# A change to a kernel

A Trainium2 kernel in raw Bass. Each change is traced through the code before it is run; then its result is given, and at the end why.

## The inputs

From the reference program:

~~~python
D_MODEL = 1024
BATCH = 1
SEQ = 256
DEPTH = 2
CHUNK = 64
Q_BLOCK = 128
NORM_EPS = 1e-6
D_RNN = D_MODEL
LRU_BLOCKS = 16
LRU_BLOCK_DIM = D_RNN // LRU_BLOCKS
CONV_WIDTH = 4
LRU_C = 8.0
DIFF_HEADS = 8
DIFF_HEAD_DIM = D_MODEL // DIFF_HEADS // 2
DIFF_WIDTH = DIFF_HEADS * 2 * DIFF_HEAD_DIM
SWA_Q_HEADS = 16
SWA_KV_HEADS = 2
SWA_HEAD_DIM = 64
SWA_GROUP = SWA_Q_HEADS // SWA_KV_HEADS
WINDOW = 128
WINDOW_CHUNKS = WINDOW // CHUNK
REL_BUCKETS = 32
REL_MAX_DISTANCE = 1024
N_ATTN_HEADS = DIFF_HEADS + SWA_Q_HEADS
N_BRANCHES = 3
PEER_HEADS = 8
PEER_N_KEYS = 128
PEER_N_EXPERTS = PEER_N_KEYS * PEER_N_KEYS
PEER_TOPK = 16
PEER_D_KEY = 256
PEER_HALF = PEER_D_KEY // 2
PEER_BLOCK = 128
SPLITS = (D_RNN, D_RNN, DIFF_WIDTH, DIFF_WIDTH, DIFF_WIDTH,
          SWA_Q_HEADS * SWA_HEAD_DIM, SWA_KV_HEADS * SWA_HEAD_DIM, SWA_KV_HEADS * SWA_HEAD_DIM)
D_IN_PROJ = sum(SPLITS)
kernel_name = "hybrid_lru_diffattn_swa_peer_block"
~~~

The reference program's inputs, by name, type and shape:

~~~text
x: float32 [1, 256, 1024]
rel_bias: float32 [32, 24]
final_norm_g: float32 [1024]
norm_mix_g: float32 [2, 1024]
w_in: float32 [2, 1024, 6400]
conv_w: float32 [2, 4, 1024]
conv_b: float32 [2, 1024]
lru_wx: float32 [2, 16, 64, 64]
lru_bx: float32 [2, 16, 64]
lru_wa: float32 [2, 16, 64, 64]
lru_ba: float32 [2, 16, 64]
lru_a_param: float32 [2, 1024]
diff_lambda: float32 [2, 4, 64]
diff_subln_g: float32 [2, 128]
swa_sinks: float32 [2, 16]
w_gate: float32 [2, 1024, 3072]
b_gate: float32 [2, 3072]
w_branch: float32 [2, 3, 1024, 1024]
w_out: float32 [2, 1024, 1024]
norm_ffn_g: float32 [2, 1024]
peer_wq: float32 [2, 1024, 2048]
peer_subkeys: float32 [2, 8, 2, 128, 128]
peer_u: float32 [2, 16384, 1024]
peer_v: float32 [2, 16384, 1024]
~~~

## The kernel

This version passes the check below. Parts that the changes do not touch are left out, as marked.

~~~python
import concourse.bass as bass
from concourse import mybir
from contextlib import ExitStack
import numpy as np
F32 = mybir.dt.float32
F32R = mybir.dt.float32r
U32 = mybir.dt.uint32
I32 = mybir.dt.int32
BF16 = mybir.dt.bfloat16
ALU = mybir.AluOpType
ACT = mybir.ActivationFunctionType
AX = mybir.AxisListType.X
P = 128
DEPTH = 2
SEQ = 256
D = 1024
DC = D // P
TT = SEQ // P
# ... lines 19 to 22 left out
N_OWN = 32
# ... lines 24 to 26 left out
KEYS = 128
# ... lines 28 to 35 left out
N_OUT = 8
N_WQ = 16
N_U = KEYS
N_V = KEYS
T_LRUX, T_LRUG, T_DQ, T_DK, T_DV, T_SQ, T_SK, T_SV = 0, 8, 16, 24, 32, 40, 48, 49
MIX_BLOCKS = N_IN + N_GATE + N_BRANCH + N_OUT
PEER_BLOCKS = N_WQ + N_U + N_V
LAYER_PAIRS = (MIX_BLOCKS + PEER_BLOCKS) // 2
V_MIXG, V_CONVW, V_CONVB, V_BX, V_BA, V_APAR, V_BGATE, V_FFNG, V_SUBLN, N_VEC = 0, 8, 40, 48, 56, 64, 72, 96, 104, 105
C_ID, C_IOTA, C_ROW, C_LANE, N_CST, C_SQUARE, C_REP, N_CST_ALL = 0, 128, 256, 257, 258, 258, 1282, 1410
N_FEAT = 8
N_DENSE = SEQ - N_OWN
# ... lines 48 to 70 left out
        self.sem, self.base = sem, 0
class Place:
    first = 0
class Chain:
    def __init__(self, eng, sem):
        self.eng, self.sem = eng, sem
        self.base, self.turn, self.per, self.n = 0, None, 0, 0
# ... lines 78 to 85 left out
        self.base, self.turn, self.per, self.n = self.base + self.n, turn, per, 0
    def leave(self, turns):
        assert self.n == self.per, (self.n, self.per)
        self.base, self.turn, self.n = self.base + turns * self.per, None, 0
def blocks_loop(eng, first, count, body):
    fours = count // 4
    if fours:
        with eng.Fori(0, fours) as n:
            for i in range(4):
                body(n * 4 + i, n * 4 + (first + i), (first + i) % 4, n, i)
    for b in range(4 * fours, count):
        body(b, first + b, (first + b) % 4, None, b - 4 * fours)
def trunk(nc, stream, u_rows, ffn_g, vecs, cst, rel_bias, bucket_onehot, lam_consts, final_g, diff_lambda, sinks,
          lru_w, subkeys, x_in, out):
    top = ExitStack()
    def sb(stack, name, shape, dt=F32):
        return stack.enter_context(nc.sbuf_tensor(name, shape, dt))
    with top:
        def sem(name):
            return top.enter_context(nc.semaphore(name))
        flags, place = [], Place()
        def flag(name, mix=0, peer=0):
            f = Flag(sem(name))
            flags.append((f, mix, peer))
            return f
        def begin(layer, peer):
            place.first = layer * 2 * LAYER_PAIRS + (MIX_BLOCKS if peer else 0)
            for f, in_mix, in_peer in flags:
                f.base = layer * (in_mix + in_peer) + (in_mix if peer else 0)
        x = sb(top, "x", [P, TT, D])
        consts = sb(top, "consts", [P, N_CST])
        vecs_sb = sb(top, "vecs_sb", [P, DEPTH, N_VEC])
        raw = sb(top, "raw", [P, 2, 2, D])
        w_hi = sb(top, "w_hi", [P, 4, 512], F32R)
# ... lines 120 to 127 stand in the diff
        warm = sb(top, "warm", [P, 1])
        halfpow = sb(top, "halfpow", [P, 16])
        zeros = sb(top, "zeros", [P, 512])
        bank = [top.enter_context(nc.psum_tensor(f"bank{i}", [P, 512], F32)) for i in range(8)]
        ident = consts[:, C_ID:C_ID + P]
        iota = consts[:, C_IOTA:C_IOTA + P]
# ... lines 134 to 138 left out
        w_hi_done, w_parts, w_used = sem("w_hi_done"), sem("w_parts"), sem("w_used")
        s_act, s_dve, s_top = sem("s_act"), sem("s_dve"), sem("s_top")
        x_in_done = [sem(f"x_in{i}") for i in range(TT)]
        const_in, vec_in, rel_in, rel_mm, line_done, line_out, hankel_out = [sem(n) for n in ("const_in", "vec_in", "rel_in", "rel_mm", "line_done", "line_out", "hankel_out")]
        gain_in, out_done, stored = sem("gain_in"), sem("out_done"), sem("stored")
        up_read = flag("up_read", N_IN + N_GATE + N_BRANCH, N_WQ + N_U)
        a_hi_done, a_parts = flag("a_hi_done", N_OUT, N_V), flag("a_parts", N_OUT, N_V)
# ... lines 146 to 152 stand in the diff
        lru_xg, lru_exp, lru_u = flag("lru_xg", DC), flag("lru_exp", DC), flag("lru_u", DC)
        lru_sqrt, lru_done, lru_out = flag("lru_sqrt", DC), flag("lru_done", 1), flag("lru_out", DC)
        vt_done, vt_read = flag("vt_done", 1), flag("vt_read", 1)
        vn_read = flag("vn_read", 4)
        sk_turned = flag("sk_turned", 4 * 16)
        hank_in = [flag(f"hank_in{i}", 8 * 16) for i in range(2)]
# ... lines 159 to 168 left out
        cand_done, cand_in, cand_top = flag("cand_done", 0, N_ROUNDS), flag("cand_in", 0, TT * PEER_HEADS + N_ROUNDS), flag("cand_top", 0, TT * PEER_HEADS)
        soft_in, soft_out, routed = flag("soft_in", 0, N_ROUNDS), flag("soft_out", 0, N_ROUNDS), flag("routed", 0, 1)
        zeros_set, cleared = sem("zeros_set"), flag("cleared", 16 * 16)
        mass_done, scattered = flag("mass_done", 0, N_ROUNDS - 1), flag("scattered", 0, 16 * P)
        spread_in = [flag(f"spread_in{i}", 0, 8 * 16) for i in range(2)]
        spread_done = flag("spread_done", 0, 16)
        rt_done, picks_in = flag("rt_done", 0, 2), flag("picks_in", 0, 1)
        feat_done, feat_out, feat_in = flag("feat_done", 0, 1), flag("feat_out", 0, 16), flag("feat_in", 0, 2 * 16)
# ... lines 177 to 182 stand in the diff
        row_used, own_gelu = flag("row_used", 0, 2 * OWN_PICKS), flag("own_gelu", 0, 1)
        def load_pairs(sp, first, end):
            def load(p, slot):
                g = p + place.first // 2
                for o in range(2):
                    sp.wait_ge(w_parts, g * 4 + (2 * o + 2))
# ... lines 189 to 191 left out
            odd = (first + place.first // 2) % 2
# ... lines 193 to 201 left out
        def used(blk):
            return (blk + place.first) * 2 + 6
        def split_hi_half(act, b, r, k):
            blk, ring = b + place.first, (r + place.first) % 4
# ... lines 206 to 208 left out
            act.wait_ge(w_used, blk * 2 + (k + 1))
            act.activation(w_hi[:, (ring % 2) * 2 + k, :], raw[:, slot, sub, 512 * k:512 * k + 512], ACT.Copy).then_inc(w_hi_done, 1)
# ... lines 211 to 213 left out
        def split_half(dve, b, r, k):
            blk, ring = b + place.first, (r + place.first) % 4
# ... lines 216 to 218 left out
            dve.tensor_tensor(w_lo[:, q, :], raw[:, slot, sub, 512 * k:512 * k + 512], w_hi[:, q, :].bitcast(F32), ALU.subtract).then_inc(w_parts, 1)
# ... lines 220 to 222 left out
        def up_half(pe, b, ring, k, ps, rhs_hi, rhs_lo, gated=False):
# ... lines 224 to 226 left out
            pe.wait_ge(w_parts, (b + place.first) * 2 + (k + 9))
            for c in range(4):
                if gated:
                    pe.wait_ge(h_done.sem, h_done.base + 4 * k + c + 1)
                hi, lo = w_hi[:, q, P * c:P * c + P], w_lo[:, q, P * c:P * c + P]
                first, last = k == 0 and c == 0, k == 1 and c == 3
                pe.matmul(ps, hi, rhs_hi(4 * k + c), start=first, stop=False)
                pe.matmul(ps, hi, rhs_lo(4 * k + c), start=False, stop=False)
                ins = pe.matmul(ps, lo, rhs_hi(4 * k + c), start=False, stop=last)
            ins.then_inc(w_used, 1)
        def up_block(pe, b, ring, ps, rhs_hi, rhs_lo, gated=False):
            for k in range(2):
                up_half(pe, b, ring, k, ps, rhs_hi, rhs_lo, gated)
        def down_part(pe, ring, acc, t, k, first, last, cols):
            a, q = ring % 2, (ring % 2) * 2 + k
            hi, lo = a_hi[:, a, cols[t]], a_lo[:, a, cols[t]]
            ps = acc[2 * t + k][:, :]
            pe.matmul(ps, hi, w_hi[:, q, :], start=first, stop=False)
            pe.matmul(ps, hi, w_lo[:, q, :], start=False, stop=False)
            return pe.matmul(ps, lo, w_hi[:, q, :], start=False, stop=last)
        def down_block(pe, b, ring, k_blk, acc, first, cols):
            blk = b + place.first
            pe.wait_ge(a_parts.sem, k_blk + (a_parts.base + 1))
            for k in range(2):
                pe.wait_ge(w_parts, blk * 2 + (k + 9))
# ... lines 252 to 257 stand in the diff
            pe.wait_ge(w_parts, blk * 2 + 10)
            for t in range(TT):
                for k in range(2):
                    down_part(pe, ring, acc, t, k, False, True, cols).then_inc(acc_done.sem, 1)
            pe.wait_ge(acc_done.sem, acc_done.base + 2 * TT)
            pe.sem_inc(w_used, 2)
        def table_of(act, ch, func):
            ch(act.activation(warm[:], halfpow[:, 0:1], func))
        def wait_x(eng, start, t, k):
            if start:
                eng.wait_ge(x_in_done[t], 16)
            else:
                eng.wait_ge(x_done.sem, x_done.base - 2 * TT + 2 * t + k + 1)
        MIX_COLS = (slice(0, P), slice(P, 2 * P))
        PEER_COLS = (slice(P, 2 * P), slice(0, P))
        def norm_squares(act, start, junk):
            for t in range(TT):
                for k in range(2):
                    wait_x(act, start, t, k)
                    act.activation(junk[:, 4 * t + 2 * k:4 * t + 2 * k + 2, :].rearrange("p a b -> p (a b)"), x[:, t, 512 * k:512 * k + 512], ACT.Square, scale=1.0 / 32, accum_out=ss[:, t, k:k + 1]).then_inc(sq_done.sem, 1)
        def norm_rstd(dve, t):
            dve.wait_ge(sq_done.sem, sq_done.base + 2 * t + 2)
            dve.scalar_tensor_tensor(out=ms[:, t:t + 1], in0=ss[:, t, 0:1], scalar=EPS, in1=ss[:, t, 1:2], op0=ALU.add, op1=ALU.add).then_inc(ms_done.sem, 1)
            dve.wait_ge(rstd_done.sem, rstd_done.base + t + 1)
        def norm_pool(pool):
            for t in range(TT):
                pool.wait_ge(ms_done.sem, ms_done.base + t + 1)
                pool.tensor_tensor(rstd[:, t:t + 1], ms[:, t:t + 1], halfpow[:, 0:1], ALU.pow).then_inc(rstd_done.sem, 1)
        def norm_diag(dve, diag):
            for t in range(TT):
                norm_rstd(dve, t)
                dve.tensor_scalar(diag[:, t, :], ident, rstd[:, t:t + 1], None, ALU.mult).then_inc(diag_done.sem, 1)
        def norm_hi(act, gain):
            for c in range(DC):
                act.wait_ge(tp_done.sem, tp_done.base + c + 1)
                act.activation(h_hi[:, c, :], bank[2 + c % 6][:, 0:SEQ], ACT.Copy, scale=gain[:, c:c + 1]).then_inc(h_hi_done.sem, 1)
        def norm_lo(dve, gain):
            for c in range(DC):
# ... lines 296 to 298 left out
        def norm_pe(pe, diag, place_of):
# ... lines 300 to 308 left out
            for c in range(6, DC):
# ... lines 310 to 312 left out
        def part_hi(act, src, k, a, n=SEQ):
            act.activation(a_hi[:, a, SEQ - n:SEQ], src(k), ACT.Copy).then_inc(a_hi_done.sem, 1)
        def part_lo(dve, src, k, a, n=SEQ):
            dve.wait_ge(a_hi_done.sem, a_hi_done.base + k + 1)
            dve.tensor_tensor(a_lo[:, a, SEQ - n:SEQ], src(k), a_hi[:, a, SEQ - n:SEQ].bitcast(F32), ALU.subtract).then_inc(a_parts.sem, 1)
        def add_to_x(dve, acc):
            for t in range(TT):
                for k in range(2):
                    part = x[:, t, 512 * k:512 * k + 512]
                    dve.wait_ge(acc_done.sem, acc_done.base + 2 * t + k + 1)
                    dve.tensor_tensor(part, part, acc[2 * t + k][:, :], ALU.add).then_inc(x_done.sem, 1)
        def one(ap):
            return ap.rearrange("p o s -> p (o s)")
        with ExitStack() as part:
# ... lines 327 to 330 left out
            def start_sync(sp):
                sp.sem_inc(w_parts, 8)
# ... lines 333 to 352 left out
            def start_tensor(pe):
                pe.sem_inc(w_used, 4)
                pe.sem_inc(up_read.sem, 2)
                pe.sem_inc(lru_mm.sem, 2)
                pe.sem_inc(lru_sig.sem, 2)
                pe.sem_inc(g_done.sem, 2)
                pe.sem_inc(hot_act.sem, 2)
                pe.wait_ge(rel_in, 32)
                pe.matmul(bank[7][0:N_BIAS, 0:N_REL], rel_sb[:], onehot_sb[:], start=True, stop=True).then_inc(rel_mm, 1)
        with ExitStack() as part:
# ... lines 363 to 399 left out
            HALVES = [2 * B_AT] + [2 * B_AT + 3 * m - (m > 0) for m in range(1, 16)] + [2 * B_BR + 16, 2 * B_BR + 18]
            def PAIRS_SPLIT(m):
                return HALVES[m + 1] // 4 + 2
            def read_at(m, late):
                last = range(HALVES[m], HALVES[m] + 2) if late else range(HALVES[m - 1] + 2, HALVES[m]) if m else ()
                return [H // 2 for H in last if H % 2]
            OUTS = (T_LRUG, T_DQ, T_SQ)
            def mix_sync(sp, layer):
# ... lines 408 to 423 left out
                sp.wait_ge(lru_u.sem, lru_u.base + DC)
# ... lines 425 to 475 left out
            def mix_scalar(act, ch, layer):
# ... lines 477 to 484 left out
                act.wait_ge(w_used, used(0))
                act.activation(proj[:, 0, :], bank[0][:, 0:SEQ], ACT.Copy).then_inc(up_read.sem, 1)
                def project(first, count, func, bias):
                    def body(k, blk, ring, n, i):
                        split_hi(act, blk + 1, (ring + 1) % 4)
                        act.wait_ge(w_used, used(blk))
# ... lines 491 to 501 left out
                def read_proj(blk, ring):
                    act.wait_ge(w_used, used(blk))
                    act.activation(one(proj[:, bass.ds(blk, 1), :]), bank[ring % 2][:, 0:SEQ], ACT.Copy).then_inc(up_read.sem, 1)
# ... lines 505 to 529 left out
                for i in range(8):
# ... lines 531 to 534 left out
                    elif i < 4:
                        act.wait_ge(w_used, used(T_DV + 7))
                        for k in range(2):
                            t = i // 2
                            act.activation(v_nat[:, t, 512 * k:512 * k + 512], bank[4 + 2 * t + k][:, :], ACT.Copy).then_inc(vn_read.sem, 1)
                    read_proj(blk, i % 4)
                for b in (48, 49):
# ... lines 542 to 545 left out
                    act.wait_ge(w_used, used(b))
                    act.activation(proj[:, b, :], bank[b % 2][:, 0:SEQ], ACT.Copy).then_inc(up_read.sem, 1)
# ... lines 548 to 550 left out
                def read_gate(b):
                    g = b - N_IN
                    act.wait_ge(w_used, used(b))
# ... lines 554 to 556 left out
                def exps(m, t):
# ... lines 558 to 560 left out
                    lo, hi = keys_of(swa, t)
# ... lines 562 to 566 left out
                def read_turned(m):
                    swa = m >= HEADS_DIFF
                    for t in range(TT):
# ... lines 570 to 572 left out
                        act.activation(prob_t[:, t, pick, :], T[:, pick, :], ACT.Copy).then_inc(pt_read.sem, 1)
                def read_values(m):
                    s, swa = m % 2, m >= HEADS_DIFF
                    for t in range(TT):
                        act.wait_ge(pv_done.sem, pv_done.base + 2 * m + t + 1)
                        if swa:
                            act.activation(proj[:, T_SQ - HEADS_DIFF + m, P * t:P * t + P], bank[6 + t][:, 0:P], ACT.Copy).then_inc(pv_read.sem, 1)
                        else:
                            act.activation(o_nat[:, t, m, :], bank[6 + t][:, 0:P], ACT.Copy, scale=rz[s][:, 2 * t:2 * t + 1]).then_inc(pv_read.sem, 1)
# ... lines 582 to 584 left out
                def swa_hi(c):
                    act.wait_ge(pv_read.sem, pv_read.base + 2 * (HEADS_DIFF + c + 4))
                    act.activation(o_hi[:, 16 + c:20 + c, :], proj[:, T_SQ + c:T_SQ + c + 4, :], ACT.Copy).then_inc(o_hi_done.sem, 1)
# ... lines 588 to 593 left out
                act.activation(v_swa[:], bank[6][:, 0:SEQ].rearrange("p (a b) -> p a b", a=TT), ACT.Copy).then_inc(vt_read.sem, 1)
                for m in range(16):
# ... lines 596 to 611 left out
                    if m in (1, 2, 3, 4):
                        c = 2 * (m - 1)
                        act.activation(o_hi[:, c:c + 2, :], proj[:, T_LRUG + c:T_LRUG + c + 2, :], ACT.Copy).then_inc(o_hi_done.sem, 1)
# ... lines 615 to 619 left out
                for k in range(8, 16):
# ... lines 621 to 623 left out
                    if k in (11, 12):
                        for i in (k - 11, k - 9):
                            t, h = i // 2, 4 * (i % 2)
                            act.wait_ge(ot_done.sem, ot_done.base + i + 1)
                            act.activation(proj[:, T_DQ + h:T_DQ + h + 4, P * t:P * t + P], bank[2 + i][:, :].rearrange("p (a b) -> p a b", a=4),
                                           ACT.Copy, scale=subln).then_inc(ot_read.sem, 1)
                    if k in (13, 14):
                        c = 4 * (k - 13)
                        act.wait_ge(ot_read.sem, ot_read.base + 4)
                        act.activation(o_hi[:, 8 + c:12 + c, :], proj[:, T_DQ + c:T_DQ + c + 4, :], ACT.Copy).then_inc(o_hi_done.sem, 1)
# ... lines 634 to 642 left out
            def mix_vector(dve, ch, layer):
# ... lines 644 to 714 left out
                with dve.Fori(0, 4) as n:
                    for k in range(2):
# ... lines 717 to 723 left out
                        dve.scalar_tensor_tensor(out=g, in0=a_sq[:, k, :], scalar=1.0, in1=g, op0=ALU.add, op1=ALU.mult).then_inc(lru_u.sem, 1)
# ... lines 725 to 739 left out
                dve.wait_ge(lru_out.sem, lru_out.base + DC)
                dve.sem_inc(lru_done.sem, 1)
                on, on_sq = [v.rearrange("p a b s -> p (a b) s") for v in (o_nat, o_sq)]
                ch(dve.tensor_scalar(subln, lam_c[:, 1:2], vec[:, V_SUBLN:V_SUBLN + 1], None, ALU.mult))
                def logits(m):
# ... lines 745 to 750 left out
                    for t in range(TT):
                        lo, hi = keys_of(swa, t)
                        f = 0 if t else P
                        for c in range(2):
                            at = 2 * t + c
                            dve.wait_ge(scored.sem, scored.base + 4 * m + 3 + c)
                            dve.tensor_tensor_reduce(out=prob(s, t)[:, c, lo:hi], in0=bank[2 + 2 * s + c][:, P * t + lo:P * t + hi],
                                                     in1=hank[:, s, c if swa else 0, lo + f:hi + f], scale=-SCALE,
                                                     scalar=nsink[:, 2 * (m - HEADS_DIFF) + c:2 * (m - HEADS_DIFF) + c + 1] if swa else 3e38,
                                                     op0=ALU.add, op1=ALU.min, accum_out=nmax[s][:, at:at + 1]).then_inc(ttr_done.sem, 1)
                def weigh_probs(m):
                    s, swa = m % 2, m >= HEADS_DIFF
                    for t in range(TT):
                        lo, hi = keys_of(swa, t)
# ... lines 765 to 767 left out
                        if swa:
                            dve.tensor_scalar(pt[:, 0, lo:hi], pt[:, 0, lo:hi], rz[s][:, 2 * t:2 * t + 1], None, ALU.mult)
                            dve.tensor_scalar(pt[:, 1, lo:hi], pt[:, 1, lo:hi], rz[s][:, 2 * t + 1:2 * t + 2], None, ALU.mult).then_inc(attn_done.sem, 1)
                        else:
                            ch(dve.scalar_tensor_tensor(out=ratio[s][:, t:t + 1], in0=rz[s][:, 2 * t + 1:2 * t + 2], scalar=nlam, in1=zsum[s][:, 2 * t:2 * t + 1],
                                                        op0=ALU.mult, op1=ALU.mult))
                            dve.scalar_tensor_tensor(out=pt[:, 0, lo:hi], in0=pt[:, 1, lo:hi], scalar=ratio[s][:, t:t + 1], in1=pt[:, 0, lo:hi],
                                                     op0=ALU.mult, op1=ALU.add).then_inc(attn_done.sem, 1)
                    if swa:
                        i = m - HEADS_DIFF
                        quarter = slice(4 * (i // 2), 4 * (i // 2) + 4)
                        if i % 2 == 0:
                            dve.wait_ge(pv_read.sem, pv_read.base + TT * HEADS_DIFF)
# ... lines 781 to 790 left out
                def gate_lru(b):
# ... lines 792 to 796 left out
                    dve.wait_ge(w_used, used(b))
# ... lines 798 to 804 left out
                for m in range(16):
# ... lines 806 to 817 left out
                    if m == 14:
                        dve.tensor_scalar(oss, oss, 1.0 / P, EPS, ALU.mult, ALU.add).then_inc(on_sum.sem, 1)
# ... lines 820 to 823 left out
                for k in range(8, 16):
# ... lines 825 to 832 left out
                    dve.wait_ge(w_used, used(blk))
                    ch(dve.tensor_tensor(gated[:, m % 2, :], gates[:, 16 + m, :], bank[ring % 2][:, 0:SEQ], ALU.mult))
                    dve.sem_inc(up_read.sem, 1)
# ... lines 836 to 841 left out
                with dve.Fori(0, 2) as n:
                    ch.enter(n, 8)
                    for i in range(4):
# ... lines 845 to 848 left out
                        dve.wait_ge(w_used, used(blk))
                        ch(dve.tensor_tensor(gated[:, i % 2, :], one(gates[:, bass.ds(m + 8 * BRANCHES[2], 1), :]), bank[ring % 2][:, 0:SEQ], ALU.mult))
                        dve.sem_inc(up_read.sem, 1)
                        acc = one(mix[:, bass.ds(m, 1), :])
                        ch(dve.tensor_tensor(acc, acc, gated[:, i % 2, :], ALU.add))
                ch.leave(2)
                dve.sem_inc(mix_done.sem, 1)
# ... lines 856 to 863 left out
            def mix_tensor(pe, layer):
# ... lines 865 to 880 left out
                def scores(m):
# ... lines 882 to 888 left out
                    for t in range(TT):
                        lo, hi = keys_of(swa, t)
                        for c in range(2):
                            r = slice(64 * c, 64 * c + 64)
                            pe.matmul(bank[2 + 2 * s + c][:, P * t + lo:P * t + hi], q[r, P * t:P * t + P], k[r, lo:hi], start=True, stop=True).then_inc(scored.sem, 1)
# ... lines 894 to 904 left out
                def values(m):
                    swa = m >= HEADS_DIFF
                    g = (m - HEADS_DIFF) // 4
                    for t in range(TT):
                        pe.wait_ge(pt_read.sem, pt_read.base + 2 * m + t + 1)
                        for c in range(2 if swa else 1):
                            for kt in range(t + 1):
                                first, last = kt == 0, kt == t
# ... lines 913 to 925 left out
                for c in range(DC):
                    blk = T_DV + c
                    for k in range(2):
                        q = (blk % 2) * 2 + k
                        pe.wait_ge(w_parts, (blk + place.first) * 2 + (k + 9))
                        for t in range(TT):
                            hi, lo, ps = h_hi[:, c, P * t:P * t + P], h_lo[:, c, P * t:P * t + P], bank[4 + 2 * t + k][:, :]
# ... lines 933 to 935 left out
                        ins.then_inc(w_used, 1)
                pe.sem_inc(up_read.sem, 8)
                blocks_loop(pe, T_SQ, B_AT - 2 - T_SQ, body)
                pe.wait_ge(lru_sig.sem, lru_sig.base + DC + 2)
# ... lines 940 to 943 left out
                for t in range(TT):
                    ins = pe.transpose(bank[6][:, P * t:P * t + P], proj[:, T_SV, P * t:P * t + P], ident)
# ... lines 946 to 955 left out
                for k in range(8, 16):
# ... lines 957 to 961 left out
                    if k == 10:
                        pe.wait_ge(on_done.sem, on_done.base + 2)
                        for i in range(4):
                            for j in range(4):
                                ins = pe.transpose(bank[2 + i][:, P * j:P * j + P], o_nat[:, i // 2, 4 * (i % 2) + j, :], ident)
                            ins.then_inc(ot_done.sem, 1)
                pe.wait_ge(o_parts.sem, o_parts.base + 12)
                blocks_loop(pe, B_BR + 16, 8, lambda k, blk, ring, n, i: up_block(pe, blk, ring, bank[ring % 2][:, 0:SEQ], *branch(1)))
                pe.wait_ge(ot_read.sem, ot_read.base + 4)
                down_block(pe, B_OUT, B_OUT % 4, 0, bank[2:6], True, MIX_COLS)
                blocks_loop(pe, B_OUT + 1, N_OUT - 2, lambda k, blk, ring, n, i: down_block(pe, blk, ring, k + 1, bank[2:6], False, MIX_COLS))
                down_last(pe, MIX_BLOCKS - 1, (MIX_BLOCKS - 1) % 4, N_OUT - 1, bank[2:6], MIX_COLS)
        with ExitStack() as part:
            A = sb(part, "A", [P, KEYS, N_DENSE])
            row = sb(part, "row", [P, RING, D])
            h_rep = sb(part, "h_rep", [P, D])
            picks = sb(part, "picks", [P, 3, P])
            picks_t = sb(part, "picks_t", [P, 2, P])
            feats = sb(part, "feats", [P, N_FEAT, P], BF16)
            turned = sb(part, "turned", [P, N_FEAT, P], BF16)
            square = sb(part, "square", [P, 4 * 256])
            square_of = square[:].bitcast(BF16).rearrange("p (i n) -> p i n", i=4)
            mass = sb(part, "mass", [P, PEER_HEADS, TOPK])
            cell_at = sb(part, "cell_at", [P, PEER_HEADS, TOPK], U32)
            hot = sb(part, "hot", [P, 2, 2, 4, P])
            best = sb(part, "best", [P, 2, 2, TOPK])
# ... lines 988 to 990 left out
            g_all, own = [hot[:].rearrange("p a b c d -> p (a b c d)")[:, D * i:D * i + D] for i in range(2)]
            turn_own = picks[:, 2, :]
# ... lines 993 to 995 left out
            own_at = turned[:, 0:2, :].rearrange("p a b -> p (a b)").bitcast(F32)
            first_of = picks[:, 1, 2 * OWN_PICKS:3 * OWN_PICKS].bitcast(I32)
            whole = feats[:, 0:2, :].rearrange("p a b -> p (a b)").bitcast(I32)
            lists = hot[:, 0, :, 0:2, :]
            again = hot[:, 1, 0, 0:2, :]
# ... lines 1001 to 1006 stand in the diff
            q_t = whole_A[:, end_A - 32 * P:end_A].rearrange("p (a s) -> p a s", s=SEQ)
            flat = whole_A[:, FREE * N_DENSE:end_A]
            UNITS = PEER_HEADS
            spot = [0]
            def scratch(n, k):
                a = spot[0]
# ... lines 1013 to 1018 left out
            B_U, B_V = N_WQ, N_WQ + N_U
            spread_tile = [h_hi[:, 4 * i:4 * i + 4, :].rearrange("p c s -> p (c s)").bitcast(F32).rearrange("p (k t) -> p k t", t=P) for i in range(2)]
            stream_rows = stream.rearrange("n b p c -> (n b p) c")
            def first_row_v(layer):
                return (layer * 2 * LAYER_PAIRS + MIX_BLOCKS + B_V) * P
            def peer_gpsimd(pool, layer):
# ... lines 1025 to 1032 left out
                for h in range(PEER_HEADS):
# ... lines 1034 to 1037 left out
                    for r in range(TOPK):
                        pool.indirect_dma_start(cells, bass.IndirectOffsetOnAxis(ap=cell_at[:, h, r:r + 1], axis=0), mass[:, h, r:r + 1], None,
                                                compute_op=ALU.add).then_inc(scattered.sem, 16)
                pool.wait_ge(scattered.sem, scattered.base + 16 * P)
                pool.wait_ge(up_read.sem, up_read.base + 2 + B_V)
# ... lines 1043 to 1060 left out
            def peer_sync(sp, layer):
# ... lines 1062 to 1065 left out
                def own_lanes():
                    sp.wait_ge(feat_done.sem, feat_done.base + 1)
                    for g in range(LANE_GROUPS):
                        for i, kept in enumerate((own_at, picks[:, 2, :])):
                            sp.dma_start(lane[N_OWN * g:N_OWN * g + N_OWN, i, :], kept[0:N_OWN, OWN_PICKS * g:OWN_PICKS * g + OWN_PICKS]).then_inc(lanes_in.sem, 16)
# ... lines 1071 to 1080 left out
            def end_sync(sp):
# ... lines 1082 to 1085 left out
                sp.wait_ge(stored, 16 * 2 * TT)
# ... lines 1087 to 1094 left out
            def peer_scalar(act, ch, layer):
# ... lines 1096 to 1099 left out
                act.wait_ge(w_used, used(0))
                act.activation(q_t[:, 0, :], bank[0][:, 0:SEQ], ACT.Copy).then_inc(up_read.sem, 1)
                def read_up(dst, func):
                    def body(k, blk, ring, n, i):
                        split_hi(act, blk + 1, (ring + 1) % 4)
                        act.wait_ge(w_used, used(blk))
# ... lines 1106 to 1108 left out
                for i in range(8):
                    act.wait_ge(sc_done.sem, sc_done.base + i + 1)
                    act.activation(score[:, 4 * i:4 * i + 4, :].rearrange("p a b -> p (a b)"), bank[2 + i % 6][:, :], ACT.Copy).then_inc(sc_read.sem, 1)
# ... lines 1112 to 1116 left out
                def stage_lists(r, u):
                    g = ROUND_UNIT[r] + u
                    act.activation(lists[:, u % 2, :, :], score[:, 2 * g:2 * g + 2, :], ACT.Copy).then_inc(lists_in.sem, 1)
# ... lines 1120 to 1123 left out
                def read_gelu(k, ring):
                    act.wait_ge(w_used, used(k + B_U))
                    act.activation(one(A[:, bass.ds(k, 1), :]), bank[ring % 2][:, 0:N_DENSE], ACT.Gelu_apprx_tanh).then_inc(up_read.sem, 1)
                def plain(first, count):
                    blocks_loop(act, B_U + first, count, lambda k, blk, ring, n, i: (split_hi(act, blk + 1, (ring + 1) % 4), read_gelu(k + first, ring)))
                for r in range(N_ROUNDS):
# ... lines 1130 to 1135 left out
                    for k in range(at + 2, pick):
# ... lines 1137 to 1144 left out
                        if k == pick - 1:
                            act.wait_ge(cand_done.sem, cand_done.base + r + 1)
                            act.activation(lists[:, 0, 0, 0:N_CAND], cand[:, 0, :], ACT.Copy).then_inc(cand_in.sem, 1)
                        read_gelu(k, ring)
                    with act.Fori(0, heads - 1) as n:
                        for i in range(4):
                            k, ring = n * 4 + (pick + i), (B_U + pick + i) % 4
                            split_hi(act, k + (B_U + 1), (ring + 1) % 4)
                            if i == 3:
                                act.wait_ge(cand_top.sem, cand_top.base + n + (ROUND_UNIT[r] + 1))
                                act.activation(one(sel_s[:, bass.ds(n, 1), :]), best[:, 0, 0, :], ACT.Copy)
                                act.activation(lists[:, 0, 0, 0:N_CAND], one(cand[:, bass.ds(n + 1, 1), :]), ACT.Copy).then_inc(cand_in.sem, 1)
# ... lines 1157 to 1160 left out
                    act.activation(sel_s[:, heads - 1, :], best[:, 0, 0, :], ACT.Copy).then_inc(cand_in.sem, 1)
# ... lines 1162 to 1181 left out
                def weighted_hot(g, s):
                    act.wait_ge(dist_done.sem, dist_done.base + g + 1)
                    act.wait_ge(g_done.sem, g_done.base + g + 1)
                    for k in range(4):
                        ins = act.activation(hot[:, s, 1, k, :], bank[6 + s][:, P * k:P * k + P], ACT.Relu, scale=-2.0, bias=picks_t[:, 1, bass.ds(g * 4 + (N_OWN + k), 1)])
# ... lines 1187 to 1198 left out
                part_hi(act, src, 0, 0, N_DENSE)
                def ahead(k, blk, ring, n, i):
                    split_hi(act, blk + 1, (ring + 1) % 4)
                    part_hi(act, src, k + 1, (ring + 1) % 2, N_DENSE)
                def eights(first, end):
                    with act.Fori(0, end - first) as n:
                        for i in range(8):
                            if i == 7:
                                act.wait_ge(spread_done.sem, n + (spread_done.base + first + 2))
                            ahead(n * 8 + (8 * first + i), n * 8 + (B_V + 8 * first + i), i % 4, n, i)
                eights(0, 8)
                act.wait_ge(row_used.sem, row_used.base + OWN_PICKS)
                act.activation(dots, dots, ACT.Gelu_apprx_tanh).then_inc(own_gelu.sem, 1)
                eights(8, 15)
# ... lines 1213 to 1225 stand in the diff
                ahead = lambda k, blk, ring, n, i: split_lo(dve, blk + 1, (ring + 1) % 4)
                blocks_loop(dve, 1, N_WQ - 1, ahead)
                def best_lists(r, behind_first):
                    dve.sem_clear(s_top)
                    for u in range(ROUND_HEADS[r]):
# ... lines 1231 to 1259 left out
                def candidates(r):
# ... lines 1261 to 1264 left out
                    for i in range(PAIR_RANKS + 1):
# ... lines 1266 to 1273 left out
                        dve.tensor_tensor(cand[:, 0:heads, o:o + m], s1, s2, ALU.add)
                        ins = dve.scalar_tensor_tensor(out=cand_i[:, 0:heads, o:o + m], in0=i1, scalar=float(KEYS), in1=i2, op0=ALU.mult, op1=ALU.add)
# ... lines 1276 to 1335 left out
                def lane_rows():
# ... lines 1337 to 1344 left out
                    dve.scalar_tensor_tensor(out=lane_at[:, 1, :], in0=key, scalar=float(1 - KEYS * KEYS), in1=code, op0=ALU.mult, op1=ALU.add).then_inc(lanes_done.sem, 1)
# ... lines 1346 to 1375 left out
                ch(dve.tensor_scalar(feats[:, 0, :], picks[:, 1, :], -float(KEYS // 2), None, ALU.add))
# ... lines 1377 to 1385 left out
                def plain_hot(g, s):
                    dve.tensor_tensor(hot[:, s, 0, :, :], spread(iota.rearrange("p (o k) -> p o k", o=1), 1, 4),
                                      spread(picks_t[:, 0, bass.ds(g * 4 + N_OWN, 4)].rearrange("p (k o) -> p k o", o=1), 2, KEYS), ALU.is_equal).then_inc(hot_done.sem, 1)
# ... lines 1389 to 1392 left out
                for b in range(B_U + FREE + 1, B_V + 1):
                    split_lo(dve, b, b % 4)
                    if b == B_V - 5:
                        dve.wait_ge(picks_in.sem, picks_in.base + 1)
                        plain_hot(0, 0)
                    if b == B_V - 4:
                        plain_hot(1, 1)
                    if b == B_V - 2:
                        lane_rows()
                dve.wait_ge(up_read.sem, up_read.base + 2 + B_V)
# ... lines 1403 to 1410 left out
                def spread_product(i):
                    there, part_a = spread_in[i % 2], A[:, 8 * i:8 * i + 8, N_DENSE - P:N_DENSE]
# ... lines 1413 to 1420 left out
                def row_add(j):
# ... lines 1422 to 1425 left out
                    dve.scalar_tensor_tensor(out=own, in0=row[:, n % RING, :], scalar=dots[:, j:j + 1], in1=own, op0=ALU.mult, op1=ALU.add).then_inc(row_used.sem, 1)
                spread_product(0)
                part_lo(dve, src, 0, 0, N_DENSE)
                dve.memset(own, 0.0)
                ch(dve.tensor_scalar(turn_own, iota, consts[:, C_LANE:C_LANE + 1], None, ALU.is_equal))
                for k in range(N_V - 1):
                    if k % 8 == 3 and k < 120:
                        spread_product((k + 5) // 8)
                    split_lo(dve, B_V + k + 1, (k + 1) % 4)
                    part_lo(dve, src, k + 1, (k + 1) % 2, N_DENSE)
# ... lines 1436 to 1441 stand in the diff
                        if k == block_of(OWN_PICKS + j):
# ... lines 1443 to 1449 stand in the diff
                body = lambda k, blk, ring, n, i: up_block(pe, blk, ring, bank[ring % 2][:, 0:SEQ], *h_rhs)
                dense = (lambda c: h_hi[:, c, N_OWN:SEQ], lambda c: h_lo[:, c, N_OWN:SEQ])
                up_dense = lambda k, blk, ring, n, i: up_block(pe, blk, ring, bank[ring % 2][:, 0:N_DENSE], *dense)
                up_block(pe, 0, 0, bank[0][:, 0:SEQ], *h_rhs, gated=True)
                blocks_loop(pe, 1, N_WQ - 1, body)
                pe.wait_ge(up_read.sem, up_read.base + 2 + N_WQ)
# ... lines 1456 to 1465 left out
                for k in range(2):
                    ins = pe.matmul(bank[4 + k][:, :], turn_own, x[:, 1, 512 * k:512 * k + 512], start=True, stop=True)
                ins.then_inc(rep_mm.sem, 1)
                blocks_loop(pe, B_U, FREE, up_dense)
                pe.wait_ge(routed.sem, routed.base + 1)
                pe.wait_ge(rep_done.sem, rep_done.base + 1)
                for i in range(2):
                    pe.transpose(bank[4 + i][:, 0:P], picks[:, 2 * i, :], ident).then_inc(rt_done.sem, 1)
                blocks_loop(pe, B_U + FREE, N_U - FREE - 4, up_dense)
                def squares(g, turn, i):
                    pe.wait_ge(hot_act.sem, hot_act.base + g + 1)
                    pe.matmul(bank[6 + i % 2][:, :], one(turned[:, bass.ds(turn + N_OWN // 16, 1), :]), square_of[:, i, :], start=True, stop=True).then_inc(dist_done.sem, 1)
# ... lines 1478 to 1486 left out
                blocks_loop(pe, B_U + N_U - 4, 3, up_dense)
                weights(0, 0)
                weights(1, 1)
                blocks_loop(pe, B_U + N_U - 1, 1, up_dense)
                squares(2, 0, 2)
                squares(3, 0, 3)
                with pe.Fori(0, N_GROUPS // 4 - 1) as n:
                    for i in range(4):
                        weights(n * 4 + (i + 2), i % 2)
# ... lines 1496 to 1507 stand in the diff
                start_sync(sp)
                for layer in range(DEPTH):
                    begin(layer, False)
                    mix_sync(sp, layer)
                    begin(layer, True)
# ... lines 1513 to 1527 left out
            def _(act):
# ... lines 1529 to 1536 left out
                norm_squares(act, False, junk)
# ... lines 1538 to 1562 left out
def constants():
# ... lines 1564 to 1570 left out
    top = bf16_bits((j * j).astype(np.float32))
# ... lines 1572 to 1620 left out
~~~

## The check

Each version is built for the chip and then run in the instruction-level simulator with its race detector on. The run must end, and the outputs must be finite and agree with the reference within bounds. A version can fail by a data race, a semaphore race, a deadlock, NaN or inf, wrong values, a read of memory that it has not written, or a refusal by the build. The simulator fills memory that was never written with NaN and refuses most reads of bytes that still belong to an earlier tile.

## Change 1, to the kernel above

~~~diff
--- before.py
+++ after.py
@@ -120,8 +120,8 @@
         w_lo = sb(top, "w_lo", [P, 4, 512], F32R)
         h_hi = sb(top, "h_hi", [P, DC, SEQ], F32R)
         h_lo = sb(top, "h_lo", [P, DC, SEQ], F32R)
-        a_hi = sb(top, "a_hi", [P, 2, SEQ], F32R)
-        a_lo = sb(top, "a_lo", [P, 2, SEQ], F32R)
+        a_two = sb(top, "a_two", [P, 2, 2, SEQ], F32R)
+        a_hi, a_lo = a_two[:, :, 0, :], a_two[:, :, 1, :]
         ss = sb(top, "ss", [P, TT, 2])
         ms = sb(top, "ms", [P, TT])
         rstd = sb(top, "rstd", [P, TT])
@@ -146,7 +146,7 @@
         sq_done, ms_done, rstd_done = flag("sq_done", 2 * TT, 2 * TT), flag("ms_done", TT, TT), flag("rstd_done", TT, TT)
         diag_done, tp_done = flag("diag_done", TT, TT), flag("tp_done", DC, DC)
         h_hi_done, h_done = flag("h_hi_done", DC, DC), flag("h_done", DC, DC)
-        acc_done, x_done = flag("acc_done", 2 * TT, 2 * TT), flag("x_done", 2 * TT, 2 * TT)
+        acc_done, x_done = flag("acc_done", 2 * TT, 0), flag("x_done", 2 * TT, 2 * TT)
         small_in = flag("small_in", 4 * 16)
         lam_sum, lam_exp, lam_done = flag("lam_sum", 1), flag("lam_exp", 1), flag("lam_done", 1)
         conv_done, lru_mm, lru_sig = flag("conv_done", DC), flag("lru_mm", DC), flag("lru_sig", DC)
@@ -177,6 +177,7 @@
         dist_done, hot_act, hot_done = flag("dist_done", 0, N_GROUPS), flag("hot_act", 0, N_GROUPS), flag("hot_done", 0, N_GROUPS)
         g_done, g_read = flag("g_done", 0, N_GROUPS), flag("g_read", 0, N_GROUPS)
         own_in = flag("own_in", 0, 16)
+        v_acc, y_half, y_done, y_turned = flag("v_acc", 0, DC), flag("y_half", 0, DC), flag("y_done", 0, DC), flag("y_turned", 0, 2 * TT)
         gain_row_in, rep_scaled, rep_mm, rep_done = flag("gain_row_in", 0, 16), flag("rep_scaled", 0, 1), flag("rep_mm", 0, 1), flag("rep_done", 0, 1)
         lanes_in, lanes_done = flag("lanes_in", 0, 2 * LANE_GROUPS * 16), flag("lanes_done", 0, 1)
         row_in = [flag(f"row_in{i}", 0, 2 * OWN_PICKS // RING * 16) for i in range(RING)]
@@ -252,6 +253,24 @@
                 for t in range(TT):
                     ins = down_part(pe, ring, acc, t, k, first, False, cols)
                 ins.then_inc(w_used, 1)
+        def up_values(pe, b, ring, k_blk, first, last=False):
+            blk, a = b + place.first, ring % 2
+            pe.wait_ge(a_parts.sem, k_blk + (a_parts.base + 1))
+            for k in range(2):
+                q = a * 2 + k
+                pe.wait_ge(w_parts, blk * 2 + (k + 9))
+                for c in range(4):
+                    acc = bank[4 * k + c]
+                    both = acc[:, 0:2 * N_DENSE].rearrange("p (i n) -> p i n", i=2)
+                    hi, lo = w_hi[:, q, P * c:P * c + P], w_lo[:, q, P * c:P * c + P]
+                    if last:
+                        pe.matmul(acc[:, 0:N_DENSE], lo, a_two[:, a, 0, N_OWN:SEQ], start=False, stop=False)
+                        pe.matmul(both, hi, a_two[:, a, :, N_OWN:SEQ], start=False, stop=True).then_inc(v_acc.sem, 1)
+                    else:
+                        pe.matmul(both, hi, a_two[:, a, :, N_OWN:SEQ], start=first, stop=False)
+                        ins = pe.matmul(acc[:, 0:N_DENSE], lo, a_two[:, a, 0, N_OWN:SEQ], start=False, stop=False)
+                if not last:
+                    ins.then_inc(w_used, 1)
         def down_last(pe, b, ring, k_blk, acc, cols):
             blk = b + place.first
             pe.wait_ge(a_parts.sem, k_blk + (a_parts.base + 1))
@@ -1001,6 +1020,7 @@
             FREE = 114
             whole_A = A[:].rearrange("p a b -> p (a b)")
             end_A = KEYS * N_DENSE
+            y = whole_A[:, 0:8 * SEQ].rearrange("p (a b) -> p a b", b=SEQ)
             junk = whole_A[:, 0:8 * SEQ].rearrange("p (a b) -> p a b", b=SEQ)
             keys_t = whole_A[:, end_A - 80 * P:end_A - 64 * P].rearrange("p (a k) -> p a k", k=KEYS)
             score = whole_A[:, end_A - 64 * P:end_A - 32 * P].rearrange("p (a k) -> p a k", k=KEYS)
@@ -1213,13 +1233,14 @@
                 blocks_loop(act, B_V + 120, 7, lambda k, blk, ring, n, i: ahead(k + 120, blk, ring, n, i))
                 if layer + 1 < DEPTH:
                     split_hi(act, PEER_BLOCKS, PEER_BLOCKS % 4)
+                for c in range(DC):
+                    act.wait_ge(v_acc.sem, v_acc.base + c + 1)
+                    act.activation(y[:, c, N_OWN:SEQ], bank[c][:, 0:N_DENSE], ACT.Copy).then_inc(y_half.sem, 1)
             def peer_vector(dve, ch, layer):
                 vec = vecs_sb[:, layer, :]
                 norm_diag(dve, diag_peer)
                 dve.wait_ge(own_in.sem, own_in.base + 16)
                 dve.tensor_scalar(turn_own, square[:, 0:P], rstd[:, 1:2], None, ALU.mult).then_inc(rep_scaled.sem, 1)
-                dve.memset(a_hi[:, :, 0:N_OWN].bitcast(F32), 0.0)
-                dve.memset(a_lo[:, :, 0:N_OWN].bitcast(F32), 0.0)
                 split_half(dve, 1, 1, 0)
                 norm_lo(dve, vec[:, V_FFNG:V_FFNG + DC])
                 split_half(dve, 1, 1, 1)
@@ -1436,6 +1457,8 @@
                     if k == block_of(OWN_PICKS):
                         dve.wait_ge(own_gelu.sem, own_gelu.base + 1)
                         ch(dve.tensor_tensor(dots, dots, lane[:, 1, :], ALU.mult))
+                    if k == 100:
+                        dve.memset(y[:, :, 0:N_OWN], 0.0)
                     for j in range(OWN_PICKS):
                         if k == block_of(j):
                             row_dot(j)
@@ -1443,7 +1466,14 @@
                             row_add(j)
                 if layer + 1 < DEPTH:
                     split_lo(dve, PEER_BLOCKS, PEER_BLOCKS % 4)
-                add_to_x(dve, bank[4:8])
+                for c in range(DC):
+                    dve.wait_ge(y_half.sem, y_half.base + c + 1)
+                    dve.tensor_tensor(y[:, c, N_OWN:SEQ], y[:, c, N_OWN:SEQ], bank[c][:, N_DENSE:2 * N_DENSE], ALU.add).then_inc(y_done.sem, 1)
+                for t in range(TT):
+                    for k in range(2):
+                        part = x[:, t, 512 * k:512 * k + 512]
+                        dve.wait_ge(y_turned.sem, y_turned.base + 2 * k + t + 1)
+                        dve.tensor_tensor(part, part, bank[2 * k + t][:, :], ALU.add).then_inc(x_done.sem, 1)
             def peer_tensor(pe, layer):
                 norm_pe(pe, diag_peer, (1, 0))
                 h_rhs = (lambda c: h_hi[:, c, :], lambda c: h_lo[:, c, :])
@@ -1496,12 +1526,20 @@
                         squares(n * 4 + (i + 4), n + 1, i)
                 weights(N_GROUPS - 2, 0)
                 weights(N_GROUPS - 1, 1)
-                down_block(pe, B_V, 0, 0, bank[4:8], True, PEER_COLS)
-                blocks_loop(pe, B_V + 1, N_V - 2, lambda k, blk, ring, n, i: down_block(pe, blk, ring, k + 1, bank[4:8], False, PEER_COLS))
+                up_values(pe, B_V, 0, 0, True)
+                blocks_loop(pe, B_V + 1, N_V - 2, lambda k, blk, ring, n, i: up_values(pe, blk, ring, k + 1, False))
+                up_values(pe, PEER_BLOCKS - 1, (PEER_BLOCKS - 1) % 4, N_V - 1, False, True)
                 pe.wait_ge(row_used.sem, row_used.base + 2 * OWN_PICKS)
                 for k in range(2):
-                    pe.matmul(bank[6 + k][:, :], turn_own, own[:, 512 * k:512 * k + 512], start=False, stop=False)
-                down_last(pe, PEER_BLOCKS - 1, (PEER_BLOCKS - 1) % 4, N_V - 1, bank[4:8], PEER_COLS)
+                    pe.wait_ge(y_done.sem, y_done.base + 2 * k + 2)
+                    pe.matmul(bank[2 * k + 1][:, :], turn_own, own[:, 512 * k:512 * k + 512], start=True, stop=False)
+                for k in range(2):
+                    pe.wait_ge(y_done.sem, y_done.base + 4 * k + 4)
+                    for t in range(TT):
+                        for c in range(4):
+                            ins = pe.matmul(bank[2 * k + t][:, P * c:P * c + P], y[:, 4 * k + c, PEER_COLS[t]], ident, start=t == 0, stop=t == 0 or c == 3)
+                        ins.then_inc(y_turned.sem, 1)
+                pe.sem_inc(w_used, 2)
         with nc.Block() as block:
             @block.sync
             def _(sp):
~~~

### Trace

1. Hunks in order.
 - `a_two [P,2,2,SEQ]` replaces `a_hi` and `a_lo`, now views of it.
 - `acc_done` counts become (4, 0).
 - `v_acc`, `y_half`, `y_done` (8 each per peer part) and `y_turned` (4) are added.
 - `up_values` accumulates into all eight banks.
 - `y` aliases the first 2048 floats of `A`.
 - ACT copies each bank into `y`. The memsets of `a_hi`/`a_lo` columns 0:32 go.
 - DVE zeroes `y[:, :, 0:32]` at k == 100, adds the second bank half, then adds banks 0 to 3 into `x`.
 - PE runs the turn of `y`, with `own` seeded into banks 1 and 3.

2. Space and views. `a_two` holds 2·2·256 floats, as the two old tensors did, so nothing grows. `a_hi[:, a, SEQ-n:SEQ]` remains a unit-stride run, and `.bitcast(F32)` keeps the element size. Left-out uses of `a_hi` cannot be examined.

3. Matmul shape and meaning. `both` covers 2·224 = 448 fp32 columns, 1792 bytes, inside one bank. The moving operand `a_two[:, a, :, N_OWN:SEQ]` is [128,2,224]; the stationary `hi` is [128,128]. Both are F32R. With experts on the contraction, bank 4k+c holds features by tokens: columns 0:224 get hi·a_hi and 224:448 get hi·a_lo. The third product lo·a_hi lands in 0:224. The sum of the halves equals the former three products.

4. Do the flags keep partial sums? In block 0, the start=True matmul writes all 448 columns, clearing and then setting their bits. The following lo matmul adds onto 0:224. Block 1 and later use start=False and add. The last block issues lo first, then `both` with stop and the increment. Each bank is started once, so no second start erases an open group.

5. Are banks 0 to 7 free at the first V block? Banks 0 and 1 held the last U outputs, read by ACT with an `up_read` increment. DVE executes `dve.wait_ge(up_read.sem, up_read.base + 2 + B_V)` before `part_lo(dve, src, 0, 0, N_DENSE)`, and PE waits for that through `a_parts.base + 1`. The ACT reads of banks 6 and 7 precede `part_hi` 0 on a FIFO queue. The `weights` output banks are in left-out lines; their DVE reads must precede `src(0)`, but this is inferred from the structure, not seen.

6. Weight ring. Each non-last `up_values` increments `w_used` once per k on its final matmul, giving 2 per block. The last gives none, then `pe.sem_inc(w_used, 2)`. Can that sequencer increment outrun the last matmuls? PE first waited for `y_done.base + 4*1 + 4` = 8, which needs `y_half` 8 and so `v_acc` 8. All value matmuls have completed. ACT's `split_hi(act, PEER_BLOCKS, ...)` needs only the block two earlier, whose increments are already made, so there is no cycle with the later `v_acc` wait.

7. Operand ring. For k = 1, ACT overwrites slot 0 with `part_hi` 2 after `split_hi` waits for block 0's two uses. The second is on the last matmul of block 0, and the Trainium skill's TensorE page says matmuls complete in program order. The `a_hi` and `a_lo` slot reads are therefore done. A middle trip, k = 60, has the same distances.

8. Removed memsets. Columns 0:32 were read by the old 128-column stationary slices. `up_values` reads only 32:256, while the mix part writes with n=SEQ. No reader of unset columns remains in the printed code.

9. Counts. `acc_done` base is 0 in mix of layer 0 and 4 in mix of layer 1; layer 0 makes four increments, so `base + 4` is exact. `v_acc` gets 2·4 = 8, `y_half` and `y_done` 8, `y_turned` 2·2 = 4, matching the flags. A left-out wait on `acc_done` that meant the peer part cannot be checked.

10. Does `y` overwrite live data? It covers 2048/224, or A blocks 0 to 9. At k = 100 DVE has passed `part_lo` 101, which waited for `a_hi_done` 102, so ACT's reads of those blocks are done. `spread_product` for i = 0, 1 was issued at or before k = 3. ACT writes columns 32:256 only after `v_acc`, behind every `a_parts`. Its writes are disjoint from the memset. The other named scratch regions lie at the end of `A`.

11. Evacuation. For c = 0, `v_acc` 1 lets ACT read bank 0 while PE works on bank 1. DVE reads columns 224:448 of bank 0 after `y_half` 1, while ACT may read bank 1. The banks differ at all times. DVE takes one PSUM input and one SBUF input, which is legal. The PSUM page's collision warning is met by these waits.

12. Turn. `y_done` 2 precedes the write of bank 1, whose two readers are then finished. `y_done` 4 precedes bank 3 and the writes of banks 0 and 1; `y_done` 8 precedes the second set. For t = 0 each start=True clears bits but not data, and the four column blocks are disjoint. For t = 1 the `own` matmul sets all 512 columns and the four others add. `PEER_COLS[1]` is 0:128, holding the own tokens, with zeros in `y` columns 0:32. The tile index agrees with the earlier accumulator. `y`, `ident`, `turn_own` and `own` are all F32.

13. Final add. DVE waits for 1, 3, 2, 4 in its order (t,k); bank 2k+t is incremented as number 2k+t+1, so each wait names its own bank. A bank being read is never the one being written.

14. Can the next layer overwrite `y` too early? `x_done` 1 comes after `y_turned` 1, while PE still reads `y` for t = 1. ACT's next `norm_squares` then writes the mix part's junk buffer, and the two parts share space after their ExitStacks close. Whether that buffer or an early SP load covers `A`'s first 8 KiB depends on left-out lines. DVE's diagonals are harmless, since they follow the wait for `y_turned` 4. This stays open, with no printed line showing an overlap.

15. Weighing. Arithmetic, flags, bank handover and counts close on printed lines. The riskiest new access is the PE read of `y` near the layer boundary; within the part, `pe.wait_ge(y_done.sem, y_done.base + 4 * k + 4)` closes it, and across layers a race is possible only through an unseen placement. The forecast is a pass, with that race as the main alternative.

Verdict before the run: it passes the check (chance of passing: 66 in 100).

### Result

The version failed with a data race.

~~~text
RaceCondition: Single-core race (core 0)
WRITE(A) without proper synchronization with prior op READ(A) which is PE instruction #16598, but this WRITE is only synchronized with PE instructions through #16597.
Prior Instruction I-23285 :  PE Matmult out=[dt.float32@bank1_set:[[512, 128], [1, 128]]] in=[dt.float32@consts_set:[[258, 128], [1, 128]], dt.float32@A_set:[[28672, 128], [1, 128]]] start_tensor_calc=False stop_tensor_calc=False tile_size=(128, 128) tile_position=(0, 0) 
Current Instruction I-9186 : ACT Activation wait:S[x_done]>=13 out=[dt.float32@A_set:[[28672, 128], [1, 512]], dt.float32@ss_set:[[4, 128], [1, 1]]] in=[dt.float32@x_set:[[2048, 128], [1, 512]], 0, 0.03125, 0] func=ActivationFunctionType.Square  update:S[sq_done]++1
~~~

## Trying a fix

The ACT write waits for `x_done` 13. Each layer adds 8, so 13 is the last peer part's first increment and the Square belongs to the closing `norm_squares(act, False, junk)`. Its 512-column output on `A` fits `junk`, which names the same floats as the new `y`. DVE makes that increment after `y_turned` 1, on the last t = 0 matmul (PE #16597). PE #16598, the first t = 1 turn into bank 1, may still read `y`. Step 14 saw this order but looked only at the mix part's buffer. The line at fault is the new wait `y_turned.base + 2 * k + t + 1`. The repair must hold back the first `x_done` until every turn is finished; waiting on DVE for all four covers both layer boundaries and the k = 1 reads.

~~~diff
--- before.py
+++ after.py
@@ -1473,5 +1473,5 @@
                     for k in range(2):
                         part = x[:, t, 512 * k:512 * k + 512]
-                        dve.wait_ge(y_turned.sem, y_turned.base + 2 * k + t + 1)
+                        dve.wait_ge(y_turned.sem, y_turned.base + 2 * TT)
                         dve.tensor_tensor(part, part, bank[2 * k + t][:, :], ALU.add).then_inc(x_done.sem, 1)
             def peer_tensor(pe, layer):
~~~

The flag gets exactly 2 * TT = 4 increments, the last on PE's final read of `y`, so `x_done` 13 now follows every turn and ACT inherits that order. PE waits for nothing from DVE between the turns, so no cycle arises, and no count or space changes. The remaining risk is a fault hidden behind this one: a left-out closing load that touches `A`, or wrong values. Layer 1 was reached cleanly, which favours a pass. Chance of passing: 87 in 100.

The patched version passed the check.

The run confirms the order of `y` reads and squares; it was not run on a chip. The patch cures the race but over-orders: for the printed squares, waits of 2, 3, 4, 4 would do, so it is false that the first `x_done` must be held back "until every turn is finished". It gives up overlap of DVE's adds with the turns. "looked only at the mix part's buffer" is false: step 14 also named "an early SP load". "PE waits for nothing from DVE between the turns" is false: it waits for `y_done`, incremented earlier.

## Why change 1 failed

A write must be synchronized with the prior read, as the message says; the Trainium skill's overview page calls unsynced concurrent access to the same memory a real hazard, so a chip could put squares into the last x sums. How often is not run. Before the change, the last value matmuls read no `A`. Its readers were likely ACT and DVE, through `src`, before `add_to_x`, so `x_done` covered them.

The trace in hindsight. Step 14 found the right window: "`x_done` 1 comes after `y_turned` 1, while PE still reads `y` for t = 1". It then assumed that the next `norm_squares` always writes "the mix part's junk buffer" and left the matter open. After layer 1 no mix part follows, and the next squares are the printed final norm's. The peer part's `junk` is defined on the line directly below `y`, so "no printed line showing an overlap" was false.

Step 10 was false where it said "The other named scratch regions lie at the end of `A`", because `junk` starts at float 0. Step 1 had listed only that "`y` aliases the first 2048 floats of `A`" and passed over that neighbour. Step 15 then called a race possible only "through an unseen placement", although this placement was printed. Its claim that "bank handover and counts close on printed lines" was also too strong: steps 5 and 9 had rested parts of both on left-out lines.

Step 14's other suspicion, the mix part's buffer over `y` at the layer boundary, was not reported in the failing run. The patched version's wait orders the squares there too, so its pass does not show where that buffer lies.

To carry over. When a change gives an engine a new read of an aliased scratch region, compare every other name on the same bytes. Follow each such name to its next writer, including the one after the last layer, and check that its wait covers the new reader's last access to the bytes that it writes.
